# A change to a kernel

A Trainium2 kernel in raw Bass. Each change is traced through the code before it is run; then its result is given, and at the end why.

## The inputs

From the reference program:

~~~python
D_MODEL = 1024
BATCH = 1
SEQ = 1024
DEPTH = 2
GRID_W = 64
CTX_LEN = 256
W_CONV = D_MODEL
W_LRU = D_MODEL
W_EVEN = W_CONV + W_LRU
N_LRU_HEADS = 8
LRU_HEAD_DIM = W_LRU // N_LRU_HEADS
CONV_WIDTH = 31
CONV_PAD = (15, 15)
SHORT_CONV_WIDTH = 4
SHORT_CONV_PAD = (2, 1)
LRU_C = 8.0
W_POOL = 2 * D_MODEL
POOL_WINDOWS = (2, 4, 8, 16)
N_POOL_GROUPS = len(POOL_WINDOWS)
POOL_GROUP_DIM = W_POOL // N_POOL_GROUPS
N_EVEN = (DEPTH + 1) // 2
N_ODD = DEPTH // 2
RMS_EPS = 1e-6
LN_EPS = 1e-5
PLE_DIM = 256
N_MIXERS = 2
EPS = 1e-6
GLA_HEADS = 4
GLA_KEY_DIM = D_MODEL // 2
GLA_VAL_DIM = D_MODEL
GLA_DK = GLA_KEY_DIM // GLA_HEADS
GLA_DV = GLA_VAL_DIM // GLA_HEADS
GLA_GATE_RANK = 16
GLA_GATE_NORMALIZER = 16.0
GLA_CHUNK = 64
GLA_IN = 2 * GLA_KEY_DIM + 2 * GLA_VAL_DIM + GLA_GATE_RANK
FOX_HEADS = 16
FOX_WIDTH = D_MODEL
FOX_HD = FOX_WIDTH // FOX_HEADS
FOX_BLOCK = 128
FOX_IN = 4 * FOX_WIDTH + FOX_HEADS
N_GLA = (DEPTH + 1) // 2
N_FOX = DEPTH // 2
def setup_inputs(seed=0):
    out = dict(first_inputs(seed))
    for name, value in second_inputs(seed + 1).items():
        if name != "x":
            out[name + "_2"] = value
    return out
def setup_inputs(seed=0):
    import zlib
    import numpy as np
    out = dict(_drawn_inputs(seed))
    spreads = {}
    factors = {'ev_conv_b': 8.0,
     'ev_ln_g': 5.155,
     'ev_ln_b': 8.0,
     'ev_b_r': 8.0,
     'ev_b_i': 8.0,
     'od_scale': 2.907,
     'norm_mixer_2': 2.912,
     'gla_o_norm_2': 5.949,
     'fox_q_norm_2': 8.0,
     'fox_k_norm_2': 8.0,
     'ple_norm_2': 8.0,
     'final_norm_2': 2.715}
    for name, (base, spread) in spreads.items():
        noise = np.random.default_rng([zlib.crc32(name.encode()), seed]).standard_normal(out[name].shape)
        drawn = base * np.exp(spread * noise) if base else spread * noise
        out[name] = __import__('jax').numpy.asarray(drawn.astype(out[name].dtype))
    for name, factor in factors.items():
        out[name] = (out[name] * factor).astype(out[name].dtype)
    return out
~~~

## The kernel

This version passes the check below. Parts that the changes do not touch are left out, as marked.

~~~python
import numpy as np
import concourse.bass as bass
from concourse import mybir
F32, F32R, BF16 = mybir.dt.float32, mybir.dt.float32r, mybir.dt.bfloat16
ALU, ACT, AX = mybir.AluOpType, mybir.ActivationFunctionType, mybir.AxisListType
P = 128
D = 1024
T = 1024
C = 256
KT = D // P
TC = T + C
HALF = 512
# ... lines 13 to 16 left out
FH = 64
LRU_C = 8.0
KB = 1024
# ... lines 20 to 45 left out
class Line:
# ... lines 47 to 52 left out
    def go(self, ins):
        ins.then_inc(self.sem, 1)
        self.k += 1
    def sync(self, back=0):
        self.eng.wait_ge(self.sem, self.base + (self.k - back))
    def repeat(self, times, steps, body):
        start = self.base + self.k
        with self.eng.Fori(0, times) as i:
            self.base, self.k = start + i * steps, 0
            body(i)
            assert self.k == steps, (self.k, steps)
        self.base, self.k = start + times * steps, 0
def build(nc, dram, out):
    base = (nc.sbuf_base + 31) // 32 * 32
    R0, R1, MISC = base + 32 * KB - 160, base + 96 * KB - 160, base + 160 * KB - 160
    assert MISC + 48 * KB <= nc.sbuf_usable_end, (MISC, nc.sbuf_usable_end)
    def sb(name, cols, at, dt=F32):
        return nc.alloc_sbuf_tensor_at("t_" + name, [P, cols], dt, offset=at)
    sems = {}
    def S(name):
        if name not in sems:
            sems[name] = nc.alloc_semaphore(name)
        return sems[name]
# ... lines 76 to 81 left out
    a2s = sb("a2s", P, vend)
    cx_rs = sb("cx_rs", C, vend + 512)
    sm = vend + 512 + 1024
    modv = sb("modv", 96, sm)
    gsc = sb("gsc", 32, sm + 384)
    silc = sb("silc", 16, sm + 512)
    sp8 = sb("sp8", 16, sm + 576)
# ... lines 89 to 95 stand in the diff
    gq = sb("gq", 1, sm + 1216)
    eps6 = sb("eps6", 1, sm + 1248)
    eps5 = sb("eps5", 1, sm + 1280)
    one1 = sb("one1", 1, sm + 1312)
    tri = sb("tri", P, sm + 1344, BF16)
    idb = sb("idb", P, sm + 1600, BF16)
    assert sm + 1856 <= R0, (sm + 1856, R0)
    h_hi, h_lo = sb("h_hi", 8192, R0, F32R), sb("h_lo", 8192, R0 + 32 * KB, F32R)
    y_hi, y_lo = sb("y_hi", 8192, R1, F32R), sb("y_lo", 8192, R1 + 32 * KB, F32R)
# ... lines 105 to 107 left out
    def V(name, j=0, n=1):
        return vec[:, bass.ds(VEC[name][0] + j, n)]
    ident, ones, heads = V("ident", 0, P), V("ones", 0, P), V("heads", 0, P)
    ps = nc.alloc_psum_tensor("ps", [P, 8, HALF], F32)
    def slot(s, cols=1024):
        return ps[:, 2 * s:2 * s + 2, :].rearrange("p a b -> p (a b)")[:, 0:cols]
# ... lines 114 to 116 left out
    def bank(b, lo=0, hi=HALF):
        return ps[:, b, lo:hi]
    def scratch(name, n, cols=1024):
        return nc.dram_tensor(name, [n * P, cols], F32, kind="Internal").ap()
    yb_hi_d, yb_lo_d, ga_d = scratch("yb_hi_d", 9), scratch("yb_lo_d", 9), scratch("ga_d", 8)
    x_d = scratch("x_d", 8)
    negc_d = nc.dram_tensor("negc_d", [16, 1024], F32, kind="Internal").ap()
    def tile(ap, m):
        return ap[bass.ds(m * P, P), :]
    def col(t, m, n=1024):
        return t[:, bass.ds(m * n, n)]
    first, n = {}, 0
    for name, times, widths in STREAMS:
        first[name] = n
# ... lines 131 to 158 left out
    d_hi, d_lo = sb("d_hi", 4096, MISC, F32R), sb("d_lo", 4096, MISC + 16 * KB, F32R)
    gs = [sb(f"gs{i}", T, MISC + (32 + 4 * i) * KB) for i in range(2)]
    up = sb("up", 8 * 80, MISC + 40 * KB)
    pa, pb = sb("pa", 8 * 80, MISC + 40 * KB + 2560), sb("pb", 8 * 80, MISC + 40 * KB + 5120)
    qin, kin, kdec, cum, te = (sb(nm, T, MISC + 4 * i * KB) for i, nm in enumerate(["qin", "kin", "kdec", "cum", "te"]))
    vt = sb("vt", 2048, MISC + 20 * KB)
    kdt = sb("kdt", T, MISC + 28 * KB)
    att = sb("att", T, MISC + 32 * KB)
    st = sb("st", 2048, MISC + 36 * KB)
# ... lines 168 to 181 stand in the diff
    block = block_cm.__enter__()
    modw = sb("modw", 16384, R1)
    ctxr = sb("ctxr", 2048, MISC + 32 * KB)
    squares = sb("squares", 10 * T, R0)
    sq0 = sb("sq0", T, MISC + 40 * KB)
    n_tmp = sb("n_tmp", T, MISC + 44 * KB)
    NCHUNK = 12
    @block.sync
    def _(sp):
# ... lines 191 to 200 left out
        for s, (name, times, widths) in enumerate(STREAMS):
            total = sum(widths)
            with sp.Fori(0, times) as i:
                at = 0
                for j, w in enumerate(widths):
                    n = first[name] + j + i * len(widths)
                    sp.wait_ge(S("w_split"), n + 1)
                    sp.dma_start(wst[j % 2][:, 0:w],
                                 dram[name][bass.ds(i * P, P), at:at + w]).then_inc(S(f"w_loaded{j % 2}"), 16)
                    at += w
        sp.wait_ge(S("out_stored"), 16 * KT)
    @block.gpsimd
    def _(pool):
        pool.sem_inc(S("w_split"), 2)
        pool.memset(tri[:, :], 0.0).then_inc(S("tri"), 1)
        pool.memset(idb[:, :], 0.0).then_inc(S("tri"), 1)
        pool.wait_ge(S("tri"), 2)
        pool.affine_select(out=tri[:, :], in_=tri[:, :], compare_op=ALU.is_ge, fill=-1e30, base=0,
                           pattern=[[-1, P]], channel_multiplier=1).then_inc(S("tri"), 1)
        pool.affine_select(out=idb[:, :], in_=idb[:, :], compare_op=ALU.not_equal, fill=1.0, base=0,
                           pattern=[[-1, P]], channel_multiplier=1).then_inc(S("tri"), 1)
        for name, times, widths in STREAMS:
            gla = name == "w_gla_in"
            with pool.Fori(0, times) as i:
                for j, w in enumerate(widths):
# ... lines 226 to 235 left out
                    pool.wait_ge(S(f"w_loaded{j % 2}"), (first[name] // 2 + j // 2 + 1) * 16 + i * (len(widths) * 8))
                    pool.wait_ge(S("w_used"), n + 1)
# ... lines 238 to 240 left out
                    pool.tensor_tensor(wl[j % 2][:, 0:w], wst[j % 2][:, 0:w], wh[j % 2][:, 0:w].bitcast(F32),
                                       ALU.subtract).then_inc(S("w_split"), 1)
    @block.tensor
    def _(pe):
        def three(out_, pairs, cols):
            n = len(pairs)
            for k, (ah, al, bh, bl) in enumerate(pairs):
                pe.matmul(out_, ah, bh[:, cols] if cols else bh, start=(k == 0), stop=False)
                pe.matmul(out_, ah, bl[:, cols] if cols else bl, start=False, stop=False)
                last = pe.matmul(out_, al, bh[:, cols] if cols else bh, start=False, stop=(k == n - 1))
            return last
# ... lines 252 to 259 stand in the diff
                for c0, cn, o in chunks or [(0, HALF, dst[:, 0:HALF]), (HALF, HALF, dst[:, HALF:2 * HALF])]:
                    src = o[1:] if isinstance(o, tuple) else (hi, lo)
                    o = o[0] if isinstance(o, tuple) else o
                    stride = T if len(o.shape) and src[0] is not hc_hi else C
                    x1 = src[0][:, (kt0 + k) * stride + c0:(kt0 + k) * stride + c0 + cn]
                    x2 = src[1][:, (kt0 + k) * stride + c0:(kt0 + k) * stride + c0 + cn]
                    pe.matmul(o, w1, x1, start=start and k == 0, stop=False)
                    pe.matmul(o, w1, x2, start=False, stop=False)
                    last = pe.matmul(o, w2, x1, start=False, stop=stop and k == kts - 1)
            return last
        def take(name, i, j):
            per = len(next(w for nm, _, w in STREAMS if nm == name))
            pe.wait_ge(S("w_split"), first[name] + j + 3 + i * per)
# ... lines 273 to 280 left out
        pe.sem_inc(S("w_used"), 2)
        stats(0, sq0)
        pe.wait_ge(S("cx_sq"), 1)
        pe.matmul(bank(5, 0, C), ones, cx_rs[:, :], start=True, stop=True).then_inc(S("cx_stats"), 1)
        pe.wait_ge(S("silc"), 1)
        for c in range(NCHUNK):
            pe.wait_ge(S(f"mod_loaded{c % 4}"), 16 * (c // 4 + 1))
            for q in range(4):
                m = 4 * c + q
                layer, m = divmod(m, 24)
                for k in range(KT):
                    at = (c % 4) * 4096 + q * 1024 + k * P
# ... lines 293 to 297 left out
        def even_head(i, q):
            h = 2 * i + q
            j = 6 * q
            nm = "w_even_in"
            evac = lambda n: pe.wait_ge(S("e_evac"), 8 * h + n)
            used = lambda ins: ins.then_inc(S("w_used"), 1)
# ... lines 304 to 307 left out
            used(project(j % 2, slot(0), h_hi, h_lo, chunks=full(slot(0), bank(6, 0, C)),
                         ready=lambda k: pe.wait_ge(S("h_ready"), k + 1)))
# ... lines 310 to 347 left out
        def out_pair(nm, i, parts, ring, tiles):
            for q in range(2):
                pe.wait_ge(S(ring), 8 * out_pair.call[nm] + 2 * i + q + 1)
            j = 0
            for p_, (hi, lo, ready) in enumerate(parts):
                for q in range(2):
                    take(nm, i, j)
                    project(j % 2, slot(q), hi, lo, ready=ready if q == 0 else None, start=(p_ == 0),
                            stop=(p_ == len(parts) - 1)).then_inc(S("w_used"), 1)
                    j += 1
        out_pair.call = {"w_even_out": 0, "w_odd_out_a": 1, "w_odd_out_b": 2, "w_gla_out": 3, "w_fox_out": 4}
# ... lines 359 to 364 left out
        with pe.Fori(0, 4) as i:
            out_pair("w_even_out", i, [(h_hi, h_lo, lambda k: pe.wait_ge(S("yb_loaded"), 32)),
                                       (y_hi, y_lo, lambda k: pe.wait_ge(S("ya_ready"), k + 1))], "x_added", 4)
        pe.wait_ge(S("w_used"), first["w_odd_in_a"] + 2)
        stats(1)
        end(pe)
        def odd_groups(part):
            nm = "w_odd_in_" + "ab"[part]
            def group(i):
# ... lines 374 to 376 left out
                for j in range(4):
                    (act, yev)[j % 2](7 + j // 2 if j % 2 == 0 else 3 + j // 2)
                    take(nm, i, j)
                    project(j % 2, slot(j), h_hi, h_lo, ready=hready(1) if j == 0 and part == 0 else None)\
                        .then_inc(S("w_used"), 1)
                for j in range(4):
                    a, b = 2 * j % 4, (2 * j + 1) % 4
                    act((9, 11, 13, 14)[j])
                    take(nm, i, 4 + 2 * j)
                    project(0, slot(a), h_hi, h_lo).then_inc(S("w_used"), 1)
                    act(10) if j == 0 else act(12) if j == 1 else yev(3 + j)
                    take(nm, i, 5 + 2 * j)
                    if j == 0:
                        pe.wait_ge(S("o_d"), 4 * g + 4)
                    project(1, slot(b), d_hi, d_lo, kts=4).then_inc(S("w_used"), 1)
            with pe.Fori(0, 2) as i:
# ... lines 393 to 401 stand in the diff
            end(pe)
        begin(pe, "odd_a")
        odd_groups(0)
        begin(pe, "oout_a")
        out_phase("w_odd_out_a", None, None, "w_odd_in_b")
        begin(pe, "odd_b")
        odd_groups(1)
        begin(pe, "oout_b")
        out_phase("w_odd_out_b", None, 2, "w_gla_rank")
        begin(pe, "final1")
        stats(3)
        end(pe)
        begin(pe, "gla")
        for j in range(2):
# ... lines 416 to 423 stand in the diff
                    x2 = h_lo[:, k * T + blk * P:k * T + (blk + 1) * P]
                    o = dst[:, blk * P:(blk + 1) * P]
                    pe.matmul(o, x1, w1, start=(k == 0), stop=False)
                    pe.matmul(o, x1, w2, start=False, stop=False)
                    last = pe.matmul(o, x2, w1, start=False, stop=(k == KT - 1))
            return last
        def gla_head(i):
            nm = "w_gla_in"
# ... lines 432 to 438 left out
            for j in range(2):
                take(nm, i, j)
                project(j, slot(j), h_hi, h_lo).then_inc(S("w_used"), 1)
            take(nm, i, 2)
            transposed(0, slot(2)).then_inc(S("w_used"), 1)
            take(nm, i, 3)
            pe.wait_ge(S("g_ab"), i + 1)
            transposed(1, slot(3)).then_inc(S("w_used"), 1)
# ... lines 447 to 455 left out
            for r in range(4):
                if r >= 2:
                    pe.wait_ge(S("g_st"), 16 * i + 4 * (r - 1) + 1)
                for c in range(4):
                    n = 4 * r + c
                    lo = 64 * (n % 2)
# ... lines 462 to 484 left out
            project(0, slot(2), h_hi, h_lo).then_inc(S("w_used"), 1)
# ... lines 486 to 493 left out
            project(1, slot(2), h_hi, h_lo).then_inc(S("w_used"), 1)
        with pe.Fori(0, 4) as i:
            gla_head(i)
        pe.wait_ge(S("w_used"), first["w_gla_out"] + 2)
# ... lines 498 to 500 left out
        def ple(r):
            nm = f"w_ple_{r}"
            def two(i):
                for q in range(2):
# ... lines 505 to 508 left out
                    project(0, slot(2 * q), p_hi, p_lo, kts=2).then_inc(S("w_used"), 1)
                    with_round(nm, m, 1)
                    project(1, slot(2 * q + 1), h_hi, h_lo, ready=hready(3 + 2 * r)).then_inc(S("w_used"), 1)
            def with_round(nm, m, j):
                pe.wait_ge(S("w_split"), first[nm] + j + 3 + m * 2)
            with pe.Fori(0, 4) as i:
                two(i)
            pe.wait_ge(S("w_used"), (first["w_fox_gate"] if r == 0 else TILES) + 2)
            stats(5 + 2 * r)
            end(pe)
        begin(pe, "ple0")
        ple(0)
        begin(pe, "fox")
        pe.wait_ge(S("tri"), 4)
        for j in range(2):
            take("w_fox_gate", 0, j)
# ... lines 525 to 597 stand in the diff
    @block.scalar
    def _(act):
        line = Line(act, S("act_line"))
        A = act.activation
        def rsqrt(dst, src, n, eps):
            line(A(dst, src, ACT.Ln, bias=eps[:, 0:1], scale=1.0 / n))
            return A(dst, dst, ACT.Exp, scale=-0.5)
        def high(r):
            act.wait_ge(S("stats"), r["stat"] + 1)
            rsqrt(xs_[:, :], slot(3), D, eps6).then_inc(S("rs"), 1)
            if r.get("op") is None:
                return
            for k in range(KT):
                t = tmp[k % r["bufs"]]
                act.wait_ge(S("n_scaled"), 8 * r["op"] + k + 1)
                A(col(h_hi, k), t[:, :], ACT.Copy).then_inc(S("n_high"), 1)
        act.wait_ge(S("vec_loaded"), 16)
        act.wait_ge(S("consts"), 1)
        A(silc[:, :], V("c", 0, 16), ACT.Silu).then_inc(S("silc"), 1)
        for k in range(KT):
# ... lines 618 to 620 left out
            A(squares[:, (k % 2) * T:(k % 2 + 1) * T], col(xr, k), ACT.Square).then_inc(S("x_sq"), 1)
        act.wait_ge(S("ctx_loaded"), 16)
        for k in range(KT):
            A(squares[:, (2 + k) * T:(2 + k) * T + C], ctxr[:, k * C:(k + 1) * C], ACT.Square).then_inc(S("c_sq"), 1)
        line(A(lt[0][:, :], V("lam", 0, 16), ACT.Abs))
        A(lt[0][:, :], lt[0][:, :], ACT.Exp, scale=-1.0).then_inc(S("lam_exp"), 1)
        act.wait_ge(S("stats"), 1)
        rsqrt(sq0[:, :], slot(3), D, eps6).then_inc(S("rs"), 1)
        act.wait_ge(S("cx_stats"), 1)
        rsqrt(cx_rs[:, :], bank(5, 0, C), D, eps6).then_inc(S("cx_rs"), 1)
        for k in range(KT):
            act.wait_ge(S("n_scaled"), k + 1)
            A(col(h_hi, k), n_tmp[:, :], ACT.Copy).then_inc(S("n_high"), 1)
        act.wait_ge(S("c_scaled"), 1)
        A(hc_hi[:, :], ctxr[:, :], ACT.Copy).then_inc(S("c_high"), 1)
# ... lines 636 to 640 left out
        def even_head(h):
            w0 = first["w_even_in"] + 2
            wu = lambda n: act.wait_ge(S("w_used"), w0 + n + 6 * h)
# ... lines 644 to 656 left out
            for g in range(4):
# ... lines 658 to 662 left out
                buf, bias = (ra, ii)[g % 2][d], V(("b_r", "b_i")[g % 2], 8 * d + h)
# ... lines 664 to 699 left out
        for k in range(KT):
# ... lines 701 to 703 left out
            A(tmp[k % 2][:, :], col(uc, k), ACT.Square).then_inc(S("ln_sq"), 1)
# ... lines 705 to 707 left out
        rsqrt(xs_[:, :], slot(3), D, eps5).then_inc(S("ln_rs"), 1)
        for k in range(KT):
            act.wait_ge(S("ln_scaled"), k + 1)
            A(col(uc, k), col(uc, k), ACT.Silu, bias=V("ln_b", k), scale=V("ln_g", k)).then_inc(S("ln_silu"), 1)
            act.wait_ge(S("ya_gated"), k + 1)
            A(col(y_hi, k), col(uc, k), ACT.Copy).then_inc(S("ya_high"), 1)
# ... lines 714 to 716 left out
            act.dma_start(col(xr, k), tile(dram["xT"], k)).then_inc(S("x_in"), 16)
        def stored(m):
            act.wait_ge(S("x_new"), m + 1)
            act.dma_start(tile(x_d, m), col(xr, m)).then_inc(S("x_stored"), 16)
# ... lines 721 to 726 left out
        def odd_groups(part):
            nm = "w_odd_in_" + "ab"[part]
            def group(i):
# ... lines 730 to 732 left out
                for j in range(4):
                    act.wait_ge(S("w_used"), w0 + j + 1 + i * 12)
# ... lines 735 to 741 left out
                for j in range(4):
                    act.wait_ge(S("w_used"), w0 + 5 + 2 * j + i * 12)
                    act.wait_ge(S("o_gs"), 4 * g + j + 1)
                    ev(A(gs[j % 2][:, :], slot(2 * j % 4), ACT.Silu))
            with act.Fori(0, 2) as i:
                group(i)
            act.wait_ge(S("o_act"), 16 * part + 24)
            end(act)
        def out_load(src):
            for k in range(KT):
                act.dma_start(col(xr, k), tile(src, k)).then_inc(S("x_in"), 16)
# ... lines 753 to 760 stand in the diff
                def stored(m):
                    act.wait_ge(S("x_new"), 8 * r + m + 1)
                    act.dma_start(tile(x_d, m), col(xr, m)).then_inc(S("x_stored"), 16)
                with act.Fori(0, KT) as m:
                    stored(m)
                out_phase.stores += 1
                act.wait_ge(S("x_stored"), 16 * 8 * out_phase.stores)
            if spec:
                high(spec)
            end(act)
        out_phase.stores = 1
# ... lines 772 to 776 left out
        with act.Fori(0, KT) as m:
            act.wait_ge(S("f1_new"), m + 1)
            act.dma_start(tile(x_d, m), col(xr, m)).then_inc(S("x_stored"), 16)
# ... lines 780 to 782 left out
        act.wait_ge(S("x_stored"), 16 * 8 * out_phase.stores)
        end(act)
        begin(act, "gla")
        act.wait_ge(S("w_used"), first["w_gla_in"] + 2)
        A(alr[0:16, :], slot(0)[0:16, :], ACT.Copy).then_inc(S("g_alr"), 1)
        def gla_head(i):
            wu = lambda n: act.wait_ge(S("w_used"), first["w_gla_in"] + 2 + n + 6 * i)
            act.dma_start(a2s[0:16, :], dram["a2"][bass.ds(i * 16, 16), :]).then_inc(S("a2_loaded"), 16)
# ... lines 791 to 794 left out
            A(te[:, :], te[:, :], ACT.Ln, bias=one1[:, 0:1]).then_inc(S("g_te"), 1)
            act.wait_ge(S("g_cum"), i + 1)
            A(te[:, :], cum[:, :], ACT.Exp, scale=1.0 / 16).then_inc(S("g_exp"), 1)
            A(kdec[:, :], cum[:, :], ACT.Exp, scale=-1.0 / 16).then_inc(S("g_exp"), 1)
            A(dec[:, :], cum[:, CH - 1::CH],
              ACT.Exp, scale=1.0 / 16).then_inc(S("g_exp"), 1)
            act.wait_ge(S("g_cl"), i + 1)
            A(kdec[:, :], kdec[:, :], ACT.Exp, scale=1.0 / 16).then_inc(S("g_exp"), 1)
            for v in range(2):
                wu(3 + v)
                A(vt[:, :].rearrange("p (b d) -> p b d", d=DV)[:, :, v * P:(v + 1) * P],
                  slot(2 + v).rearrange("p (b d) -> p b d", d=P), ACT.Copy).then_inc(S("g_v"), 1)
# ... lines 807 to 818 left out
            A(osq[:, T:2 * T], slot(1), ACT.Square).then_inc(S("g_sq"), 1)
            wu(5)
            act.wait_ge(S("g_kdt"), i + 1)
            A(att[:, :], slot(2), ACT.Silu).then_inc(S("g_g0"), 1)
            act.wait_ge(S("g_ss"), i + 1)
            rsqrt(cum[:, :], slot(3), DV, eps6).then_inc(S("g_rs"), 1)
            wu(6)
            A(kdt[:, :], slot(2), ACT.Silu).then_inc(S("g_g1"), 1)
# ... lines 827 to 834 left out
        def ple(r, name):
            begin(act, name)
            p_load(r, r)
            nm = f"w_ple_{r}"
            def two(i):
                for q in range(2):
                    m = 2 * i + q
                    act.wait_ge(S("w_used"), first[nm] + 4 + 2 * m)
# ... lines 843 to 846 left out
            if r == 0:
                with act.Fori(0, KT) as m:
                    act.wait_ge(S("p_new"), m + 1)
                    act.dma_start(tile(x_d, m), col(xr, m)).then_inc(S("x_stored"), 16)
# ... lines 851 to 853 left out
                act.wait_ge(S("x_stored"), 16 * 8 * out_phase.stores)
# ... lines 855 to 859 left out
        act.wait_ge(S("f_min"), 1)
        r16 = slice(0, 16)
        line(A(fz[1][r16, :], slot(0)[r16, :], ACT.Abs, bias=vec[0:16, VEC["b_f"][0]:VEC["b_f"][0] + 1]))
        line(A(fz[1][r16, :], fz[1][r16, :], ACT.Exp, scale=-1.0))
        A(fz[1][r16, :], fz[1][r16, :], ACT.Ln, bias=one1[0:16, 0:1]).then_inc(S("f_te"), 1)
        act.wait_ge(S("f_c"), 1)
# ... lines 866 to 921 stand in the diff
            act.wait_ge(S("out_ready"), k + 1)
            act.dma_start(tile(out, k), col(xr, k)).then_inc(S("out_stored"), 16)
        act.wait_ge(S("out_stored"), 16 * KT)
    @block.vector
    def _(dve):
        line = Line(dve, S("dve_line"))
        TT_, TS, STT = dve.tensor_tensor, dve.tensor_scalar, dve.scalar_tensor_tensor
        for t, v in ((eps6, 1e-6), (eps5, 1e-5), (one1, 1.0)):
# ... lines 930 to 960 left out
        line(STT(out=lt[2][:, :], in0=lt[2][:, :], scalar=2.0, in1=lt[1][:, :], op0=ALU.mult, op1=ALU.add))
# ... lines 962 to 1057 left out
        dve.sem_inc(S("x_added"), 2)
# ... lines 1059 to 1096 left out
        def normalize(stat, op, gain=None, layer=None):
# ... lines 1098 to 1118 left out
        def odd_groups(part):
            nm = "w_odd_in_" + "ab"[part]
            v3 = lambda t: t[:, :].rearrange("p (r c) -> p r c", c=80)
            for i in range(2):
# ... lines 1123 to 1126 left out
                for j in range(4):
                    for b in range(2):
                        dve.wait_ge(S("o_u"), 8 * g + 2 * j + b + 1)
                        bufs = [pa, pb]
# ... lines 1131 to 1195 left out
        def gla_head(i):
            wu = lambda n: dve.wait_ge(S("w_used"), first["w_gla_in"] + 2 + n + 6 * i)
# ... lines 1198 to 1227 left out
            for v, sem in enumerate(("g_g0", "g_g1")):
# ... lines 1229 to 1241 left out
        def ple(r, name):
# ... lines 1243 to 1247 left out
            TT_(p_lo[:, :], pf[:, :], p_hi[:, :].bitcast(F32), ALU.subtract).then_inc(S("p_split"), 1)
# ... lines 1249 to 1268 left out
        r16 = slice(0, 16)
        dve.wait_ge(S("w_used"), first["w_fox_in"] + 2)
        TS(fz[0][r16, :], slot(0)[r16, :], vec[0:16, VEC["b_f"][0]:VEC["b_f"][0] + 1], 0.0, ALU.add, ALU.min)\
            .then_inc(S("f_min"), 1)
        line(dve.memset(fz[3][r16, :], 1.0))
        dve.wait_ge(S("f_te"), 1)
        line(TT_(fz[0][r16, :], fz[1][r16, :], fz[0][r16, :], ALU.subtract))
# ... lines 1276 to 1328 stand in the diff
        ple(1, "ple1")
        begin(dve, "end")
        for k in range(KT):
            STT(out=col(xr, k), in0=col(xr, k), scalar=V("final_norm", k), in1=xs_[:, :], op0=ALU.mult,
                op1=ALU.mult).then_inc(S("out_ready"), 1)
    block_cm.__exit__(None, None, None)
# ... lines 1335 to 1368 left out
    for n, src in (("w_gla_out", "gla_w_out_2"), ("w_fox_out", "fox_w_out_2")):
# ... lines 1370 to 1377 left out
def _vectors(a):
    f = np.float32
    t = np.arange(ROW)
    v = {
# ... lines 1382 to 1388 left out
        "k_norm": np.tile(a["fox_k_norm_2"], (1, 2)).T,
# ... lines 1390 to 1396 left out
    for name, (_, n) in VEC.items():
# ... lines 1398 to 1415 left out
~~~

## The check

Each version is built for the chip and then run in the instruction-level simulator with its race detector on. The run must end, and the outputs must be finite and agree with the reference within bounds. A version can fail by a data race, a semaphore race, a deadlock, NaN or inf, wrong values, a read of memory that it has not written, or a refusal by the build. The simulator fills memory that was never written with NaN and refuses most reads of bytes that still belong to an earlier tile.

## Change 1, to the kernel above

~~~diff
--- before.py
+++ after.py
@@ -89,7 +89,7 @@
     nsp8 = sb("nsp8", 16, sm + 640)
     lt = [sb(f"lt{i}", 16, sm + 704 + 64 * i) for i in range(3)]
     dec = sb("dec", 16, sm + 896)
-    mx = [sb(f"mx{i}", 1, sm + 960 + 32 * i) for i in range(2)]
+    nma = [sb(f"nma{i}", 1, sm + 960 + 32 * i) for i in range(2)]
     nmx = [sb(f"nmx{i}", 1, sm + 1024 + 32 * i) for i in range(2)]
     psm = [sb(f"psm{i}", 1, sm + 1088 + 32 * i) for i in range(2)]
     rps = [sb(f"rps{i}", 1, sm + 1152 + 32 * i) for i in range(2)]
@@ -168,14 +168,24 @@
     cmask = sb("cmask", T, MISC + 44 * KB)
     alr = sb("alr", T, R1 + 60 * KB)
     osq = sb("osq", 2048, MISC)
-    qh, ql, kh, kl = (sb(nm, T, MISC + 4 * i * KB, F32R) for i, nm in enumerate(["qh", "ql", "kh", "kl"]))
-    vh, vl = sb("vh", T, MISC + 16 * KB, F32R), sb("vl", T, MISC + 20 * KB, F32R)
-    negc = sb("negc", T, MISC + 24 * KB)
-    lg = [sb(f"lg{i}", T, MISC + (28 + 4 * i) * KB) for i in range(2)]
-    pth, ptl = sb("pth", T, MISC + 36 * KB, F32R), sb("ptl", T, MISC + 40 * KB, F32R)
-    fsq, frs = sb("fsq", T, MISC + 36 * KB), sb("frs", T, MISC + 40 * KB)
-    gf = sb("gf", T, MISC + 44 * KB)
+    pair_buf = []
+    for par in range(2):
+        at = MISC + 24 * KB * par
+        b = {nm: sb(f"{nm}{par}", T, at + 4 * KB * n, F32R) for n, nm in enumerate(["qh", "ql", "kh", "kl", "vh", "vl"])}
+        b |= {nm + "_f": sb(f"{nm}_f{par}", T, at + 4 * KB * n) for n, nm in enumerate(["qh", "ql", "kh", "kl"])}
+        b["gf"] = sb(f"gf{par}", T, R1 + (40 + 4 * par) * KB)
+        pair_buf.append(b)
+    negc = [sb(f"negc{i}", T, R1 + (32 + 4 * i) * KB) for i in range(2)]
+    lg = [sb(f"lg{i}", T, R1 + (48 + 4 * i) * KB) for i in range(2)]
+    pth = [sb(f"pth{i}", HALF, R1 + (56 + 2 * i) * KB, F32R) for i in range(2)]
+    ptl = [sb(f"ptl{i}", HALF, R1 + (60 + 2 * i) * KB, F32R) for i in range(2)]
+    yf = sb("yf", 8192, R1)
     fz = [sb(f"fz{i}", T, MISC + 4 * i * KB) for i in range(4)]
+    STEPS = [divmod(s, 8) for s in range(16)]
+    UNITS = [(s, lo, min(lo + 4, t + 1)) for s, (_, t) in enumerate(STEPS) for lo in range(0, t + 1, 4)]
+    UNITS_OF = [[q for q, un in enumerate(UNITS) if un[0] == s] for s in range(16)]
+    NU = len(UNITS)
+    assert NU % 3 == 0 and NU % 2 == 0
     pf = sb("pf", 2048, R1 + 16 * KB)
     p_hi, p_lo = sb("p_hi", 2048, R1, F32R), sb("p_lo", 2048, R1 + 8 * KB, F32R)
     block_cm = nc.Block()
@@ -252,8 +262,9 @@
         def wtile(s, kts=8, off=0):
             return [(wh[s][:, off + 128 * k:off + 128 * k + 128], wl[s][:, off + 128 * k:off + 128 * k + 128])
                     for k in range(kts)]
-        def project(s, dst, hi, lo, kts=8, off=0, kt0=0, ready=None, chunks=None, start=True, stop=True):
-            for k in range(kts):
+        def project(s, dst, hi, lo, kts=8, off=0, kt0=0, ready=None, chunks=None, start=True, stop=True,
+                    ks=None):
+            for k in ks or range(kts):
                 w1, w2 = wtile(s, kts, off)[k]
                 if ready:
                     ready(k)
@@ -393,9 +404,9 @@
                 group(i)
             pe.wait_ge(S("w_used"), first["w_odd_out_" + "ab"[part]] + 2)
             end(pe)
-        def out_phase(nm, ready, stat, after):
+        def out_phase(nm, ready, stat, after, operand=(y_hi, y_lo)):
             with pe.Fori(0, 4) as i:
-                out_pair(nm, i, [(y_hi, y_lo, ready)], "x_added", 2)
+                out_pair(nm, i, [(*operand, ready)], "x_added", 2)
             pe.wait_ge(S("w_used"), first[after] + 2)
             if stat is not None:
                 stats(stat)
@@ -416,8 +427,8 @@
             take("w_gla_rank", 0, j)
             project(j, slot(0), h_hi, h_lo, kts=4, kt0=4 * j, ready=lambda k, j=j: hready(2)(4 * j + k),
                     start=(j == 0), stop=(j == 1)).then_inc(S("w_used"), 1)
-        def transposed(s, dst):
-            for blk in range(8):
+        def transposed(s, dst, blocks=range(8)):
+            for blk in blocks:
                 for k in range(KT):
                     w1, w2 = wtile(s)[k]
                     x1 = h_hi[:, k * T + blk * P:k * T + (blk + 1) * P]
@@ -525,73 +536,115 @@
             project(j, slot(0), h_hi, h_lo, kts=4, kt0=4 * j, ready=lambda k, j=j: hready(4)(4 * j + k),
                     start=(j == 0), stop=(j == 1)).then_inc(S("w_used"), 1)
         pe.wait_ge(S("f_negc"), 1)
-        def fox_pair(i):
-            nm = "w_fox_in"
-            pe.wait_ge(S("f_go"), i + 1)
-            for j in range(2):
-                take(nm, i, j)
-                project(j, slot(j), h_hi, h_lo).then_inc(S("w_used"), 1)
-            for j in range(2):
-                pe.wait_ge(S("f_sq"), 2 * i + j + 1)
-                for b in range(2):
-                    last = pe.matmul(slot(2 + j)[:, b * HALF:(b + 1) * HALF], heads, fsq[:, b * HALF:(b + 1) * HALF],
-                                     start=True, stop=True)
+        def share(n, it0):
+            cuts = [0, (n + 2) // 4, (n + 1) * 3 // 8, (5 * n) // 8, (3 * n) // 4, (7 * n) // 8, n]
+            return {2 * it0 + k: range(cuts[k], cuts[k + 1]) for k in range(6)}
+        Q_AT, K_AT, V_AT = share(8, 0), share(8, 5), share(8, 10)
+        G_AT = {27: range(0, 2), 28: range(2, 4), 29: range(4, 5), 30: range(5, 7), 31: range(7, 8)}
+        def project_pair(p, it, half, first_pair=False):
+            nm, n = "w_fox_in", 2 * it + half
+            def tile_part(j, at, free):
+                if n == min(at):
+                    free()
+                    take(nm, p, j)
+                for k in at[n]:
+                    last = project(j % 2, slot(3), h_hi, h_lo, ks=(k,))
+                if n == max(at):
+                    last.then_inc(S("w_used"), 1)
+            if n in Q_AT:
+                tile_part(0, Q_AT, lambda: None if first_pair else pe.wait_ge(S("f_g"), p))
+            if n in K_AT:
+                tile_part(1, K_AT, lambda: pe.wait_ge(S("f_nrm"), 2 * p + 1))
+            if n in G_AT:
+                tile_part(3, G_AT, lambda: pe.wait_ge(S("f_vl"), p + 1))
+            if n in (7, 17):
+                j = (n - 7) // 10
+                pe.wait_ge(S("f_sq"), 2 * p + j + 1)
+                b = pair_buf_of(project_pair.par)[("qh_f", "kh_f")[j]]
+                for c in range(2):
+                    last = pe.matmul(bank(6 + c), heads, b[:, c * HALF:(c + 1) * HALF], start=True, stop=True)
                 last.then_inc(S("f_ss"), 1)
-            take(nm, i, 2)
-            transposed(0, slot(0)).then_inc(S("w_used"), 1)
-            take(nm, i, 3)
-            project(1, slot(1), h_hi, h_lo).then_inc(S("w_used"), 1)
-            pe.wait_ge(S("f_ready"), i + 1)
-            def scores(s):
-                hh, t = divmod(s, 8)
-                rows = slice(64 * hh, 64 * hh + 64)
-                n = (t + 1) * P
-                if s >= 2:
-                    pe.wait_ge(S("f_max"), 16 * i + s - 1)
-                for c0 in range(0, n, HALF):
-                    cn = min(HALF, n - c0)
-                    o = slot(2 + s % 2)[:, c0:c0 + cn]
-                    diag = c0 + cn == n
-                    a = slice(t * P, (t + 1) * P)
-                    b = slice(c0, c0 + cn)
-                    pe.matmul(o, qh[rows, a], kh[rows, b], start=True, stop=False)
-                    pe.matmul(o, qh[rows, a], kl[rows, b], start=False, stop=False)
-                    last = pe.matmul(o, ql[rows, a], kh[rows, b], start=False, stop=not diag)
-                    if diag:
-                        last = pe.matmul(slot(2 + s % 2)[:, n - P:n], idb[:, :], tri[:, :], start=False, stop=True)
+            if n in V_AT:
+                if n == min(V_AT):
+                    pe.wait_ge(S("f_nrm"), 2 * p + 2)
+                    take(nm, p, 2)
+                for blk in V_AT[n]:
+                    last = transposed(0, slot(3), (blk,))
+                if n == max(V_AT):
+                    last.then_inc(S("w_used"), 1)
+        def pair_buf_of(par):
+            return pair_buf[par]
+        def scores(p, par, s):
+            B, (hh, t) = pair_buf[par], STEPS[s]
+            rows = slice(64 * hh, 64 * hh + 64)
+            if s == 0:
+                pe.wait_ge(S("f_vl"), p + 1)
+            for q in UNITS_OF[s]:
+                _, lo, hi = UNITS[q]
+                pe.wait_ge(S("f_max"), NU * p + q + 1)
+                o = bank(q % 3, 0, (hi - lo) * P)
+                a, b = slice(t * P, (t + 1) * P), slice(lo * P, hi * P)
+                pe.matmul(o, B["qh"][rows, a], B["kh"][rows, b], start=True, stop=False)
+                pe.matmul(o, B["qh"][rows, a], B["kl"][rows, b], start=False, stop=False)
+                last = pe.matmul(o, B["ql"][rows, a], B["kh"][rows, b], start=False, stop=hi <= t)
+                if hi == t + 1:
+                    last = pe.matmul(bank(q % 3, (hi - lo - 1) * P, (hi - lo) * P), idb[:, :], tri[:, :],
+                                     start=False, stop=True)
                 last.then_inc(S("f_qk"), 1)
-            def turn(s):
-                t = s % 8
-                pe.wait_ge(S("f_prob"), 16 * i + s + 1)
-                if s >= 1:
-                    pe.wait_ge(S("f_pt"), 16 * i + s)
-                for b in range(t + 1):
-                    last = pe.transpose(slot(0)[:, b * P:(b + 1) * P], lg[s % 2][:, b * P:(b + 1) * P], ident)
+        def turn(p, s):
+            pe.wait_ge(S("f_prob"), 16 * p + s + 1)
+            for q in UNITS_OF[s]:
+                _, lo, hi = UNITS[q]
+                pe.wait_ge(S("f_pt"), NU * p + q + 1)
+                for b in range(lo, hi):
+                    last = pe.transpose(bank(3 + q % 2, (b - lo) * P, (b - lo + 1) * P),
+                                        lg[s % 2][:, b * P:(b + 1) * P], ident)
                 last.then_inc(S("f_t"), 1)
-            def values(s):
-                hh, t = divmod(s, 8)
-                if s == 8:
-                    pe.wait_ge(S("f_y"), 2 * i + 1)
-                pe.wait_ge(S("f_pt"), 16 * i + s + 1)
-                o = slot(1)[:, t * P:(t + 1) * P]
-                for b in range(t + 1):
-                    c = slice(b * P, (b + 1) * P)
-                    pe.matmul(o, vh[:, c], pth[:, c], start=(b == 0), stop=False)
-                    pe.matmul(o, vl[:, c], pth[:, c], start=False, stop=False)
-                    last = pe.matmul(o, vh[:, c], ptl[:, c], start=False, stop=(b == t))
+        def values(p, par, s):
+            B, (hh, t) = pair_buf[par], STEPS[s]
+            if s % 4 == 0:
+                pe.wait_ge(S("f_y"), 4 * p + s // 4 + 1)
+            for q in UNITS_OF[s]:
+                _, lo, hi = UNITS[q]
+                pe.wait_ge(S("f_pt"), NU * p + q + 3)
+                o = bank(5, (t % 4) * P, (t % 4 + 1) * P)
+                for b in range(lo, hi):
+                    c, d = slice(b * P, (b + 1) * P), slice((b - lo) * P, (b - lo + 1) * P)
+                    pe.matmul(o, B["vh"][:, c], pth[q % 2][:, d], start=(b == 0), stop=False)
+                    pe.matmul(o, B["vl"][:, c], pth[q % 2][:, d], start=False, stop=False)
+                    last = pe.matmul(o, B["vh"][:, c], ptl[q % 2][:, d], start=False, stop=(b == t))
                 last.then_inc(S("f_pv"), 1)
-            scores(0)
+        def fox_pair(p, par, more=True):
             for s in range(16):
                 if s < 15:
-                    scores(s + 1)
-                turn(s)
-                values(s)
-        with pe.Fori(0, 8) as i:
-            fox_pair(i)
-        pe.wait_ge(S("f_pv"), 128)
+                    scores(p, par, s + 1)
+                elif more:
+                    scores(p + 1, 1 - par, 0)
+                if s:
+                    values(p, par, s - 1)
+                project_pair.par = 1 - par
+                if more:
+                    project_pair(p + 1, s, 0)
+                turn(p, s)
+                if more:
+                    project_pair(p + 1, s, 1)
+            values(p, par, 15)
+        pe.sem_inc(S("f_t"), 3)
+        pe.sem_inc(S("f_pv"), 2)
+        project_pair.par = 0
+        for it in range(16):
+            for half in range(2):
+                project_pair(0, it, half, first_pair=True)
+        scores(0, 0, 0)
+        with pe.Fori(0, 3) as i:
+            fox_pair(2 * i, 0)
+            fox_pair(2 * i + 1, 1)
+        fox_pair(6, 0)
+        fox_pair(7, 1, more=False)
+        pe.wait_ge(S("f_pv"), 8 * NU + 2)
         end(pe)
         begin(pe, "fout")
-        out_phase("w_fox_out", None, 6, "w_ple_1")
+        out_phase("w_fox_out", lambda k: pe.wait_ge(S("yf_ready"), k + 1), 6, "w_ple_1", (h_hi, h_lo))
         begin(pe, "ple1")
         ple(1)
         begin(pe, "end")
@@ -753,8 +806,10 @@
         begin(act, "odd_a")
         act.sem_inc(S("o_act"), 8)
         odd_groups(0)
-        def out_phase(r, name, spec=None, store=True):
+        def out_phase(r, name, spec=None, store=True, before=None):
             begin(act, name)
+            if before:
+                before()
             out_load(x_d)
             if store:
                 n0 = 8 * out_phase.stores
@@ -866,56 +921,69 @@
         act.dma_start(negc_d, fz[2][r16, :]).then_inc(S("f_negc_out"), 16)
         act.wait_ge(S("f_negc_out"), 16)
         act.sem_inc(S("f_negc"), 1)
-        def fox_pair(i):
-            wu = lambda n: act.wait_ge(S("w_used"), first["w_fox_in"] + 2 + n + 4 * i)
-            act.wait_ge(S("f_go"), i + 1)
-            for j in range(2):
-                wu(1 + j)
-                line(A(lg[j][:, :], slot(j), ACT.Copy))
-                if j == 1:
-                    act.wait_ge(S("f_ss"), 2 * i + 1)
-                A(fsq[:, :], lg[j][:, :], ACT.Square).then_inc(S("f_sq"), 1)
-            for j in range(2):
-                act.wait_ge(S("f_ss"), 2 * i + j + 1)
-                if j == 1:
-                    act.wait_ge(S("f_nrm"), 2 * i + 1)
-                rsqrt(frs[:, :], slot(2 + j), FH, eps6).then_inc(S("f_rs"), 1)
-            act.wait_ge(S("f_nrm"), 2 * i + 1)
-            A(qh[:, :], lg[0][:, :], ACT.Copy).then_inc(S("f_high"), 1)
-            act.wait_ge(S("f_nrm"), 2 * i + 2)
-            A(kh[:, :], lg[1][:, :], ACT.Copy).then_inc(S("f_high"), 1)
-            wu(3)
-            A(vh[:, :], slot(0), ACT.Copy).then_inc(S("f_high"), 1)
-            wu(4)
-            A(gf[:, :], slot(1), ACT.Silu).then_inc(S("f_g"), 1)
-            def load_c(hh):
-                act.dma_start(negc[:, :], negc_d[bass.ds(2 * i + hh, 1), :].to_broadcast((P, T)))\
-                    .then_inc(S("f_cin"), 16)
-            load_c(0)
-            def expo(s):
-                t = s % 8
-                n = (t + 1) * P
-                act.wait_ge(S("f_nmx"), 16 * i + s + 1)
-                A(lg[s % 2][:, 0:n], lg[s % 2][:, 0:n], ACT.Exp, bias=nmx[s % 2][:, 0:1],
-                  accum_out=psm[s % 2][:, 0:1]).then_inc(S("f_exp"), 1)
-            def pt_high(s):
-                n = (s % 8 + 1) * P
-                act.wait_ge(S("f_t"), 16 * i + s + 1)
-                if s >= 1:
-                    act.wait_ge(S("f_pv"), 16 * i + s)
-                A(pth[:, 0:n], slot(0)[:, 0:n], ACT.Copy).then_inc(S("f_ph"), 1)
-            expo(0)
+        def load_c(p, hh):
+            act.dma_start(negc[hh][:, :], negc_d[bass.ds(2 * p + hh, 1), :].to_broadcast((P, T)))\
+                .then_inc(S(f"f_cin{hh}"), 16)
+        def pair_work(p, par, it):
+            B = pair_buf[par]
+            wu = lambda n: act.wait_ge(S("w_used"), first["w_fox_in"] + 2 + n + 4 * p)
+            for j, (raw, sq, high_) in enumerate((("ql_f", "qh_f", "qh"), ("kl_f", "kh_f", "kh"))):
+                if it == 3 + 5 * j:
+                    wu(1 + j)
+                    line(A(B[raw][:, :], slot(3), ACT.Copy))
+                    A(B[sq][:, :], B[raw][:, :], ACT.Square).then_inc(S("f_sq"), 1)
+                if it == 4 + 5 * j:
+                    act.wait_ge(S("f_ss"), 2 * p + j + 1)
+                    rsqrt(slot(3), slot(3), FH, eps6).then_inc(S("f_rs"), 1)
+                if it == 5 + 5 * j:
+                    act.wait_ge(S("f_nrm"), 2 * p + j + 1)
+                    A(B[high_][:, :], B[raw][:, :], ACT.Copy).then_inc(S("f_high"), 1)
+            if it == 13:
+                wu(3)
+                A(B["vh"][:, :], slot(3), ACT.Copy).then_inc(S("f_high"), 1)
+            if it == 15:
+                wu(4)
+                A(B["gf"][:, :], slot(3), ACT.Silu).then_inc(S("f_g"), 1)
+        def expo(p, s):
+            n = (STEPS[s][1] + 1) * P
+            act.wait_ge(S("f_max"), NU * p + UNITS_OF[s][-1] + 4)
+            A(lg[s % 2][:, 0:n], lg[s % 2][:, 0:n], ACT.Exp, bias=nmx[s % 2][:, 0:1], scale=-1.0,
+              accum_out=psm[s % 2][:, 0:1]).then_inc(S("f_exp"), 1)
+        def pt_high(p, s):
+            for q in UNITS_OF[s]:
+                n = (UNITS[q][2] - UNITS[q][1]) * P
+                act.wait_ge(S("f_t"), NU * p + q + 4)
+                act.wait_ge(S("f_pv"), NU * p + q + 1)
+                A(pth[q % 2][:, 0:n], bank(3 + q % 2, 0, n), ACT.Copy).then_inc(S("f_ph"), 1)
+        def fox_pair(p, par, more=True):
             for s in range(16):
-                if s == 7:
-                    act.wait_ge(S("f_max"), 16 * i + 8)
-                    load_c(1)
                 if s < 15:
-                    expo(s + 1)
-                pt_high(s)
-        line.repeat(8, 4, fox_pair)
-        act.wait_ge(S("f_ph"), 128)
+                    expo(p, s + 1)
+                elif more:
+                    expo(p + 1, 0)
+                pt_high(p, s)
+                if more:
+                    pair_work(p + 1, 1 - par, s)
+                    if s in (8, 15):
+                        act.wait_ge(S("f_max"), NU * p + NU // 2 * (1 + s // 15) + 3)
+                        load_c(p + 1, s // 15)
+        for it in range(16):
+            pair_work(0, 0, it)
+        load_c(0, 0)
+        load_c(0, 1)
+        expo(0, 0)
+        def two_pairs(i):
+            fox_pair(2 * i, 0)
+            fox_pair(2 * i + 1, 1)
+        line.repeat(3, 8, two_pairs)
+        fox_pair(6, 0)
+        fox_pair(7, 1, more=False)
+        act.wait_ge(S("f_ph"), 8 * NU)
         end(act)
-        out_phase(4, "fout", {"stat": 6, "op": 5, "bufs": 3}, store=False)
+        def y_high():
+            for k in range(KT):
+                A(col(h_hi, k), col(yf, k), ACT.Copy).then_inc(S("yf_high"), 1)
+        out_phase(4, "fout", {"stat": 6, "op": 5, "bufs": 3}, store=False, before=y_high)
         ple(1, "ple1")
         begin(act, "end")
         for k in range(KT):
@@ -1276,53 +1344,82 @@
         dve.tensor_tensor_scan(out=fz[2][r16, :], data0=fz[3][r16, :], data1=fz[0][r16, :], initial=0.0,
                                op0=ALU.mult, op1=ALU.add).then_inc(S("f_c"), 1)
         dve.wait_ge(S("f_negc"), 1)
-        dve.sem_inc(S("f_go"), 1)
-        def fox_pair(i):
-            for j in range(2):
-                dve.wait_ge(S("f_rs"), 2 * i + j + 1)
-                STT(out=lg[j][:, :], in0=lg[j][:, :], scalar=gq[:, 0:1] if j == 0 else V("k_norm"), in1=frs[:, :],
-                    op0=ALU.mult, op1=ALU.mult).then_inc(S("f_nrm"), 1)
-            for n, (lo, src, hi) in enumerate(((ql, lg[0], qh), (kl, lg[1], kh), (vl, None, vh))):
-                dve.wait_ge(S("f_high"), 3 * i + n + 1)
-                line.go(TT_(lo[:, :], src[:, :] if src is not None else slot(0), hi[:, :].bitcast(F32), ALU.subtract))
-            line.sync()
-            dve.wait_ge(S("f_g"), i + 1)
-            dve.sem_inc(S("f_ready"), 1)
-            def top(s):
-                t = s % 8
+        dve.sem_inc(S("f_max"), 3)
+        dve.sem_inc(S("f_pt"), 2)
+        dve.sem_inc(S("f_y"), 1)
+        def pair_work(p, par, it):
+            B = pair_buf[par]
+            for j, (raw, hi, lo) in enumerate((("ql_f", "qh", "ql"), ("kl_f", "kh", "kl"))):
+                if it == 4 + 5 * j:
+                    dve.wait_ge(S("f_rs"), 2 * p + j + 1)
+                    STT(out=B[raw][:, :], in0=B[raw][:, :], scalar=gq[:, 0:1] if j == 0 else V("k_norm"),
+                        in1=slot(3), op0=ALU.mult, op1=ALU.mult).then_inc(S("f_nrm"), 1)
+                if it == 5 + 5 * j:
+                    dve.wait_ge(S("f_high"), 3 * p + j + 1)
+                    line(TT_(B[lo][:, :], B[raw][:, :], B[hi][:, :].bitcast(F32), ALU.subtract))
+            if it == 13:
+                dve.wait_ge(S("f_high"), 3 * p + 3)
+                TT_(B["vl"][:, :], slot(3), B["vh"][:, :].bitcast(F32), ALU.subtract).then_inc(S("f_vl"), 1)
+        def top(p, s):
+            hh, t = STEPS[s]
+            for q in UNITS_OF[s]:
+                _, lo, hi = UNITS[q]
+                dve.wait_ge(S("f_qk"), NU * p + q + 1)
+                if s in (0, 8) and lo == 0:
+                    dve.wait_ge(S(f"f_cin{hh}"), 16 * p + 16)
+                if lo == 0:
+                    dve.wait_ge(S("f_t"), NU * p + (UNITS_OF[s - 2][-1] + 4 if s >= 2 else s + 1 + s * 1))
+                else:
+                    dve.wait_ge(S("f_max"), NU * p + q + 3)
+                dve.sem_inc(S("max_begun"), 1)
+                dve.tensor_tensor_reduce(lg[s % 2][:, lo * P:hi * P], bank(q % 3, 0, (hi - lo) * P),
+                                         negc[hh][:, lo * P:hi * P], -1.0, 3e38 if lo == 0 else nma[s % 2][:, 0:1],
+                                         ALU.add, ALU.min, (nmx if hi == t + 1 else nma)[s % 2][:, 0:1])\
+                    .then_inc(S("f_max"), 1)
+        def fox_pair(p, par, more=True):
+            for s in range(16):
+                hh, t = STEPS[s]
                 n = (t + 1) * P
-                dve.wait_ge(S("f_qk"), 16 * i + s + 1)
-                dve.wait_ge(S("f_cin"), 32 * i + 16 * (s // 8) + 16)
-                if s >= 2:
-                    dve.wait_ge(S("f_t"), 16 * i + s - 1)
-                dve.sem_inc(S("max_begun"), 1)
-                dve.tensor_tensor_reduce(lg[s % 2][:, 0:n], slot(2 + s % 2)[:, 0:n], negc[:, 0:n], 1.0, -3e38,
-                                         ALU.add, ALU.max, mx[s % 2][:, 0:1]).then_inc(S("f_max"), 1)
-                dve.wait_ge(S("f_max"), 16 * i + s + 1)
-                TS(nmx[s % 2][:, :], mx[s % 2][:, :], -1.0, None, ALU.mult).then_inc(S("f_nmx"), 1)
-            top(0)
-            for s in range(16):
-                n = (s % 8 + 1) * P
-                hh = s // 8
                 if s < 15:
-                    top(s + 1)
-                dve.wait_ge(S("f_exp"), 16 * i + s + 1)
+                    top(p, s + 1)
+                elif more:
+                    top(p + 1, 0)
+                dve.wait_ge(S("f_exp"), 16 * p + s + 1)
                 line(dve.reciprocal(rps[s % 2][:, :], psm[s % 2][:, :]))
                 TS(lg[s % 2][:, 0:n], lg[s % 2][:, 0:n], rps[s % 2][:, 0:1], None, ALU.mult).then_inc(S("f_prob"), 1)
-                dve.wait_ge(S("f_ph"), 16 * i + s + 1)
-                TT_(ptl[:, 0:n], slot(0)[:, 0:n], pth[:, 0:n].bitcast(F32), ALU.subtract).then_inc(S("f_pt"), 1)
-                if s % 8 == 7:
-                    r = slice(64 * hh, 64 * hh + 64)
-                    dve.wait_ge(S("f_pv"), 16 * i + s + 1)
-                    line(TT_(gf[r, :], slot(1)[r, :], gf[r, :], ALU.mult))
-                    dve.sem_inc(S("f_y"), 1)
-                    yh_, yl_ = y_hi[r, bass.ds(i * T, T)], y_lo[r, bass.ds(i * T, T)]
-                    line(dve.tensor_copy(yh_, gf[r, :]))
-                    line(TT_(yl_, gf[r, :], yh_.bitcast(F32), ALU.subtract))
-            dve.sem_inc(S("f_go"), 1)
-        line.repeat(8, 3 + 16 + 6, fox_pair)
+                if s % 4 == 0 and s:
+                    outputs(p, par, s // 4 - 1)
+                for q in UNITS_OF[s]:
+                    m = (UNITS[q][2] - UNITS[q][1]) * P
+                    dve.wait_ge(S("f_ph"), NU * p + q + 1)
+                    TT_(ptl[q % 2][:, 0:m], bank(3 + q % 2, 0, m), pth[q % 2][:, 0:m].bitcast(F32), ALU.subtract)\
+                        .then_inc(S("f_pt"), 1)
+                if more:
+                    pair_work(p + 1, 1 - par, s)
+            outputs(p, par, 3)
+        def outputs(p, par, e):
+            r = slice(64 * (e // 2), 64 * (e // 2) + 64)
+            c = (e % 2) * HALF
+            dve.wait_ge(S("f_pv"), NU * p + UNITS_OF[4 * e + 3][-1] + 3)
+            if e == 0:
+                dve.wait_ge(S("f_g"), p + 1)
+            TT_(yf[r, bass.ds(p * T + c, HALF)], bank(5)[r, :], pair_buf[par]["gf"][r, c:c + HALF], ALU.mult)\
+                .then_inc(S("f_y"), 1)
+        for it in range(16):
+            pair_work(0, 0, it)
+        top(0, 0)
+        def two_pairs(i):
+            fox_pair(2 * i, 0)
+            fox_pair(2 * i + 1, 1)
+        line.repeat(3, 2 * (16 + 2), two_pairs)
+        fox_pair(6, 0)
+        fox_pair(7, 1, more=False)
+        dve.wait_ge(S("f_y"), 33)
         end(dve)
         begin(dve, "fout")
+        for k in range(KT):
+            dve.wait_ge(S("yf_high"), k + 1)
+            TT_(col(h_lo, k), col(yf, k), col(h_hi, k).bitcast(F32), ALU.subtract).then_inc(S("yf_ready"), 1)
         residual(4, None, "w_fox_out", True)
         normalize(6, 5, gain=("ple_norm", 8))
         end(dve)
~~~

### Trace

1. Hunks in order.
 - `mx` becomes `nma`, same size and address.
 - The fox buffers are relaid: `pair_buf` holds two 24 KiB sets in MISC, and R1 holds `yf`, `negc`, `gf`, `lg`, `pth`, `ptl`. `STEPS` and `UNITS` are new.
 - `project` gains `ks`, PE's `out_phase` an `operand`, `transposed` its `blocks`.
 - PE's fox phase is software pipelined: banks 0-2 scores, 3-4 transposes, 5 values, 6-7 (slot 3) the next pair's projections.
 - ScalarE's `out_phase` gains `before`. Its fox phase gets `pair_work`, in-place `rsqrt` in slot(3), `f_cin0/1`, and `y_high`.
 - VectorE gets a negated min-reduction, `outputs` into `yf`, the `f_vl` and `yf_ready` semaphores, and seeded counts.

2. Layout in bytes. One set is 6 x 4 KiB = 24 KiB, so two fill MISC's 48 KiB exactly. In R1: yf 0-32, negc 32-40, gf 40-48, lg 48-56, pth 56-60, ptl 60-64 KiB. Each `pth` is 512 x 4 = 2 KiB. Nothing overlaps except the deliberate `_f` aliases. `fz` shares MISC 0-16 KiB. Its last reader is the DMA to `negc_d`, and `f_negc` rises only after `f_negc_out` 16. PE's first pair projection waits for `f_negc`, so the first write of `ql_f0` is later. That closes.

3. Units. Per head, t = 0..3 give one unit and t = 4..7 give two, so 12; NU = 24, divisible by 3 and 2, and bank parity carries across pairs. Unit q writes bank q%3 after `f_max >= NU*p+q+1`. The seed is 3, and unit q-3's reduction brings it to q+1. At q=0 the seed satisfies 1; at p=1, q=0 the need is 25 = 3+22, so unit 21 is done, which is the previous user of bank 0.

4. Is `lg` free when `top` writes it? For s >= 2 it waits for `UNITS_OF[s-2][-1] + 4`; `f_t` is seeded with 3, so that is exactly the last transpose of s-2. For s=0 the wait is NU*p+1: step 14 ends at unit 21, giving 24(p-1)+25 = 24p+1. For s=1 it is 24p+3, and step 15 ends at unit 23, giving 24(p-1)+27. Both match.

5. Does the negation keep the softmax? `tensor_tensor_reduce(..., -1.0, 3e38, ALU.add, ALU.min, ...)` leaves -(qk+negc) and its minimum, which is -max. `expo` takes scale -1.0 and bias `nmx`, so x - max. The mask's -1e30 becomes +1e30 and exponentiates to 0. For two-unit steps the second takes `nma[s % 2]` as start. The Trainium skill warns that such a same-engine scalar read goes stale without a semaphore; `f_max >= NU*p+q+3` is 3+(q-1)+1, the completion of unit q-1. That the builder takes a [P,1] start value is not shown by any printed line.

6. Transposes and values. `turn` waits for `f_pt >= q+1` with seed 2, so unit q-2's subtraction is done; that subtraction waited for `f_ph`, so both readers have left bank 3+q%2. `pt_high` waits for `f_t` q+4 (unit q transposed) and `f_pv` q+1 (seed 2, unit q-2 consumed), so pth[q%2] is free. `values` waits for `f_pt` q+3, unit q complete. `ptl` is ordered behind the same `f_pv` through `f_ph`.

7. Bank 5. Steps 4e..4e+3 fill four 128-column groups. `start=(b == 0)` clears the bits of the bank, but earlier groups are finished and their data stays. In a two-unit step, the second unit keeps start=False, with no other start in bank 5 between. The next quartet waits for `f_y >= 4p+e+1`; seed 1 plus e earlier outputs. `outputs` waits for the last unit's `f_pv` +3, e.g. e=0: 3+3=6=2+4. Reads and writes alternate without a collision.

8. Slot 3. `share(8,...)` cuts are 0,2,3,5,6,7,8, covering all eight; G covers 2+2+1+2+1=8. `ks=(k,)` keeps `start and k == 0` and the stop at 7. Q waits for `f_g >= p`; the sums of squares wait for `f_sq`, issued after the line-synced copy out of slot(3). K waits for `f_nrm` 2p+1, after VectorE has read the in-place rsqrt; V for 2p+2; G for `f_vl`. Every hand-over is covered. ScalarE's fp32 writes to PSUM are legal.

9. Can the three engines block each other? At it 3, PE does half 0, `turn(3)`, then the squares at n=7; ScalarE's copy follows `pt_high(3)`, which needs `turn(3)` and `f_pv` of unit 1, issued before `turn(3)`. At n=10 PE needs VectorE's it 4, already fed. At n=27 (it 13, half 1) it needs `f_vl` from VectorE's it 13: that needs `f_ph` of units 18 and 19. Unit 19 needs `f_pv` of unit 17, step 12, issued before `turn(13)`. `top(14)` needs `scores(14)`, issued at the start of it 13. ScalarE's it 15 waits for the G tile, finished at n=31 after `turn(15)`. No cycle.

10. `values(4)` on PE's it 5 needs `outputs` 0, done on VectorE's it 4 after `values(3)` on PE's it 4. `outputs(p,par,3)` follows VectorE's loop, while PE runs `values(15)` unconditionally. Final counts: `f_pv` 194, `f_ph` 192, `f_y` 33; all reached.

11. Line counts. ScalarE: two copies and two rsqrt lines per pair, 8 per two pairs. VectorE: 16 reciprocals and 2 subtractions, 36. Both asserts hold.

12. `negc`. Head 0 is reloaded at s=8 after `f_max >= 24p+15`, i.e. units 0-11 reduced; head 1 at s=15 after 24p+27. Each has its own semaphore and one load in flight, so `f_cin` at 16p+16 means full arrival.

13. Cross-pair reuse. Set 1-par is rewritten for p+1 from it 3; pair p-1's last reader is `values(15)`, earlier in PE order than the projection ScalarE waits for. `scores(p+1)` waits for `f_vl`, which follows `f_high` 3 and the synced `ql`, `kl` writes. `gf` is rewritten at it 15, long after `outputs(p-1)`, chained through `f_y` and PE.

14. Output phase. `yf` is split into h_hi (`yf_high`) and h_lo (`yf_ready`), and PE waits per k. `high` rewrites h_hi only after `stats` 7, which PE produces after the last out matmul. `begin`/`end`, the lines inside `residual`, and the place of `xr` are left out. The even output phase uses both h and y as operands while its x additions run, which suggests no x tile lies there. `max_begun` has no printed waiter.

15. Weighing: counts, banks and cycles all close. The riskiest new access is the shared slot(3), passed through PE, ScalarE and VectorE beside live attention, closed by the `f_g`/`f_nrm`/`f_vl` waits. What remains is the [P,1] start operand and the unseen phase barriers. The forecast is that the version passes.

Verdict before the run: it passes the check (chance of passing: 84 in 100).

### Result

The version passed the check.

## Why change 1 passed

A near version deadlocked:

~~~text
DeadlockException: Deadlock detected!
simulate(): machine quiescent with 7 timeline(s) still parked — deadlock:
  Core 0: PE waits for DVE, DVE waits for ACT, ACT waits for PE.
  The program has branches, so an instruction said to be still to come may never run.
  Core 0: PE is stuck at I-6692 (RegisterAlu, just before kernel.py:277): f_vl (Sem160) is 1 and must be >= 2. DVE I-13627 (TensorTensor, kernel.py:1361) would add 1, but comes 3 instructions after I-13621, where DVE is stuck; 2 more instructions would add to it.
[cut]
~~~

From that version to this one:

~~~diff
--- before.py
+++ after.py
@@ -540,5 +540,6 @@
             cuts = [0, (n + 2) // 4, (n + 1) * 3 // 8, (5 * n) // 8, (3 * n) // 4, (7 * n) // 8, n]
             return {2 * it0 + k: range(cuts[k], cuts[k + 1]) for k in range(6)}
-        Q_AT, K_AT, V_AT, G_AT = share(8, 0), share(8, 5), share(8, 10), share(8, 13)
+        Q_AT, K_AT, V_AT = share(8, 0), share(8, 5), share(8, 10)
+        G_AT = {27: range(0, 2), 28: range(2, 4), 29: range(4, 5), 30: range(5, 7), 31: range(7, 8)}
         def project_pair(p, it, half, first_pair=False):
             nm, n = "w_fox_in", 2 * it + half
~~~

The place most easily broken is the gate tile, whose first part waits for `f_vl` in the middle of live attention. `G_AT` starts at n=27, which is it 13, half 1. `fox_pair` calls `project_pair(p + 1, s, 1)` after `turn(p, s)`, so `turn(13)` is already issued when PE waits for `f_vl`. Its transposes raise `f_t` for units 18 and 19, `pt_high(13)` raises `f_ph`, and VectorE then passes its `f_ph` waits and reaches `pair_work` it 13, which raises `f_vl`.

The near version used `share(8, 13)`, whose smallest key is 26: it 13, half 0, before `turn(13)`. There PE waits for `f_vl`, VectorE waits for `f_ph` before its it 13 work, and ScalarE waits for `f_t` from the turn that PE has not reached. The message names this ring, with `f_vl` 1 where 2 is needed. That is pair 1's projection inside pair 0; the prologue, which runs no turns, had already given the 1. That VectorE's stuck instruction is the `f_ph` wait is likely; the message does not print its semaphore.

The new table still covers all eight slices, 2+2+1+2+1, so `w_used` rises once at n=31. The rule, that a wait must not precede its own engine's work on which the awaited increment depends, follows from the code and is confirmed by the message.

The trace in hindsight. The forecast was right. Step 9 decided it: it placed n=27 in "it 13, half 1", after `turn(13)`, and followed `f_vl` back through `f_ph` of units 18 and 19. Step 8 recounted the slices. The result settles step 5's doubt whether the builder and simulator take a [P,1] start value for `tensor_tensor_reduce`. Step 14 rested on left-out lines for `begin`, `end`, `residual` and the place of `xr`, and inferred the last from the even output phase; the pass shows no fault there in the simulator. No chip run is shown.

To carry over. When projection work is interleaved with a pipelined loop, check for each half-step slot whether its wait stands before or after the same engine's instruction on which the awaited increment depends, and do this in the steady loop, because a prologue without that dependence can run through.
